# A change to a kernel

A Trainium2 kernel in Tile. Each change is traced through the code before it is run; then its result is given, and at the end why.

## The inputs

From the reference program:

~~~python
D_MODEL = 2048
BATCH = 1
SEQ = 256
DEPTH = 1
DEC_BATCH = 8
DEC_SEQ = 16
PAST_LEN = 512
CHUNK = 64
Q_BLOCK = 128
EPS = 1e-6
MLA_HEADS = 8
Q_LORA = 512
KV_LORA = 512
NOPE_DIM = 128
ROPE_DIM = 64
V_DIM = 128
ROPE_THETA = 10000.0
MLA_SCALE = (NOPE_DIM + ROPE_DIM) ** -0.5
GLA_HEADS = 4
GLA_DK = 128
GLA_DV = 256
GATE_RANK = 16
GATE_TAU = 16.0
MLA_WIDTH = MLA_HEADS * V_DIM
GLA_WIDTH = GLA_HEADS * GLA_DV
MIX_WIDTH = MLA_WIDTH + GLA_WIDTH
IN_SPLITS = (Q_LORA, KV_LORA, ROPE_DIM, GLA_HEADS * GLA_DK, GLA_HEADS * GLA_DK, GLA_WIDTH, GATE_RANK, GLA_WIDTH)
D_IN = Q_LORA + KV_LORA + ROPE_DIM + 2 * GLA_HEADS * GLA_DK + GLA_WIDTH + GATE_RANK + GLA_WIDTH
D_FF = -(-8 * D_MODEL // (3 * 256)) * 256
PLE_DIM = 256
kernel_name = "hybrid_mla_gla_streaming_step"
_drawn_inputs = setup_inputs
def setup_inputs(seed: int = 0) -> dict:
    key = jax.random.key(seed)
    ks = jax.random.split(key, 32)
    def nrm(k, shape, scale):
        return jax.random.normal(k, shape, jnp.float32) * scale
    def gain(k, n):
        return 1.0 + 0.05 * jax.random.normal(k, (DEPTH, n), jnp.float32)
    return {
        "x_prompt": nrm(ks[0], (BATCH, SEQ, D_MODEL), 1.0),
        "x_sample": nrm(ks[1], (DEC_BATCH, DEC_SEQ, D_MODEL), 1.0),
        "cache_ckv": nrm(ks[2], (DEPTH, DEC_BATCH, PAST_LEN, KV_LORA), 1.0),
        "cache_krope": nrm(ks[3], (DEPTH, DEC_BATCH, PAST_LEN, ROPE_DIM), 1.0),
        "state_gla": nrm(ks[4], (DEPTH, DEC_BATCH, GLA_HEADS, GLA_DK, GLA_DV), 2.0),
        "p_prompt": nrm(ks[5], (DEPTH, BATCH, SEQ, PLE_DIM), 1.0),
        "p_sample": nrm(ks[6], (DEPTH, DEC_BATCH, DEC_SEQ, PLE_DIM), 1.0),
        "g_pre_mix": gain(ks[7], D_MODEL),
        "w_in": nrm(ks[8], (DEPTH, D_MODEL, D_IN), D_MODEL ** -0.5),
        "g_q": gain(ks[9], Q_LORA),
        "w_uq": nrm(ks[10], (DEPTH, Q_LORA, MLA_HEADS * (NOPE_DIM + ROPE_DIM)), Q_LORA ** -0.5),
        "w_uk": nrm(ks[11], (DEPTH, KV_LORA, MLA_HEADS, NOPE_DIM), KV_LORA ** -0.5),
        "g_kv": gain(ks[12], KV_LORA),
        "w_ga": nrm(ks[13], (DEPTH, GATE_RANK, GLA_HEADS * GLA_DK), GATE_RANK ** -0.5),
        "b_ga": nrm(ks[14], (DEPTH, GLA_HEADS * GLA_DK), 0.1),
        "w_uv": nrm(ks[15], (DEPTH, KV_LORA, MLA_HEADS, V_DIM), KV_LORA ** -0.5),
        "g_gla": gain(ks[16], GLA_DV),
        "w_out": nrm(ks[17], (DEPTH, MIX_WIDTH, D_MODEL), MIX_WIDTH ** -0.5),
        "g_post_mix": gain(ks[18], D_MODEL),
        "g_pre_ffn": gain(ks[19], D_MODEL),
        "w_gate": nrm(ks[20], (DEPTH, D_MODEL, D_FF), D_MODEL ** -0.5),
        "w_up": nrm(ks[21], (DEPTH, D_MODEL, D_FF), D_MODEL ** -0.5),
        "w_down": nrm(ks[22], (DEPTH, D_FF, D_MODEL), D_FF ** -0.5),
        "g_post_ffn": gain(ks[23], D_MODEL),
        "w_ple": nrm(ks[24], (DEPTH, PLE_DIM, D_MODEL), PLE_DIM ** -0.5),
        "w_ple_gate": nrm(ks[25], (DEPTH, D_MODEL, D_MODEL), D_MODEL ** -0.5),
    }
def setup_inputs(seed=0):
    import zlib
    import numpy as np
    out = dict(_drawn_inputs(seed))
    spreads = {}
    factors = {'g_q': 6.184}
    for name, (base, spread) in spreads.items():
        noise = np.random.default_rng([zlib.crc32(name.encode()), seed]).standard_normal(out[name].shape)
        drawn = base * np.exp(spread * noise) if base else spread * noise
        out[name] = __import__('jax').numpy.asarray(drawn.astype(out[name].dtype))
    for name, factor in factors.items():
        out[name] = (out[name] * factor).astype(out[name].dtype)
    return out
~~~

## The kernel

This version passes the check below. Parts that the changes do not touch are left out, as marked.

~~~python
from contextlib import ExitStack
import numpy as np
import concourse.bass as bass
import concourse.tile as tile
from concourse import mybir
from concourse._compat import with_exitstack
F32 = mybir.dt.float32
F32R = mybir.dt.float32r
AF = mybir.ActivationFunctionType
ALU = mybir.AluOpType
AX = mybir.AxisListType
P = 128
DM = 2048
TP = 256
NB = 8
LB = 16
TS = NB * LB
T = TP + TS
NK = DM // P
PAST = 512
EPS = 1e-6
CKV = 512
NOPE = 128
ROPE = 64
NH = 8
GH = 4
DV = 256
FF = 5632
NFF = FF // P
FGROUPS = (8, 8, 8, 8, 8, 4)
SCALE = float((NOPE + ROPE) ** -0.5)
QG_SCALE = float(128 ** -0.5)
LEVELS = ((64, 32, 16, 8, 4, 2, 1), (64, 32, 16, 8, 4, 2, 1), (8, 4, 2, 1))
LV = (64, 32, 16, 8, 4, 2, 1)
C_ID, C_ONE, C_SW, C_UP, C_US = 0, 128, 256, 384, 512
C_LV = 640
C_SM = C_LV + 64 * len(LV)
C_COS = C_SM + 256
C_SIN = C_COS + T
C_DUP = C_SIN + T
C_DSW = C_DUP + 128
C_PAR = C_DSW + 128
NCST = C_PAR + 2
G_PRE, G_POST, G_FPRE, G_FPOST, G_Q, G_KV, G_GLA = 0, 16, 32, 48, 64, 68, 72
NG = 74
@with_exitstack
def layer(ctx: ExitStack, tc: tile.TileContext, I, O):
    nc = tc.nc
    pe, dve, act, pool, sp = nc.tensor, nc.vector, nc.scalar, nc.gpsimd, nc.sync
    const = ctx.enter_context(tc.tile_pool(name="const", bufs=1))
    stream = ctx.enter_context(tc.tile_pool(name="stream", bufs=3))
    acts = ctx.enter_context(tc.tile_pool(name="acts", bufs=1))
    psum = ctx.enter_context(tc.tile_pool(name="psum", bufs=8, space=bass.MemoryType.PSUM))
    def bank(name):
        return psum.tile([P, 512], F32, name=name, tag="b")
    def load(src, cols, parts=P):
        raw = stream.tile([P, 2048], F32, name="raw", tag="raw")
        sp.dma_start(out=raw[:parts, :cols], in_=src)
        return raw
    def split(raw, cols, step=1024):
        out = []
        for c in range(0, cols, step):
            n = min(step, cols - c)
            h = stream.tile([P, 1024], F32R, name="wh", tag="wh")
            l = stream.tile([P, 1024], F32R, name="wl", tag="wl")
            act.copy(out=h[:, :n], in_=raw[:, c:c + n])
            dve.tensor_tensor(out=l[:, :n], in0=raw[:, c:c + n], in1=h.bitcast(F32)[:, :n], op=ALU.subtract)
            out.append((h, l))
        return out
    def weights(src, cols=2048, step=1024):
        with tc.high_priority(offset=PRIO):
            return split(load(src, cols), cols, step)
    def mm3(out, w, a, start, stop):
        pe.matmul(out, lhsT=w[0], rhs=a[0], start=start, stop=False)
        pe.matmul(out, lhsT=w[0], rhs=a[1], start=False, stop=False)
        pe.matmul(out, lhsT=w[1], rhs=a[0], start=False, stop=stop)
    def at(hl, *idx):
        return hl[0][idx], hl[1][idx]
    def to_hl(hl, idx, src):
        h, l = at(hl, *idx)
        act.copy(out=h, in_=src)
        dve.tensor_tensor(out=l, in0=src, in1=h.bitcast(F32), op=ALU.subtract)
    PRIO = 3000
    gains = const.tile([P, NG], F32, name="gains")
    sp.dma_start(out=gains, in_=I["gains"])
    cst = const.tile([P, NCST], F32, name="cst")
    epst = const.tile([P, 3], F32, name="epst")
# ... lines 88 to 90 left out
    ident = cst[:, C_ID:C_ID + P]
    ones = cst[:, C_ONE:C_ONE + P]
    def g(col, n=0):
        return gains[:, col + n:col + n + 1]
    def rstd(out, total, n, logscale=False):
        act.activation(out=out, in_=total, func=AF.Ln, scale=1.0 / n, bias=epst[:, 0:1])
        if logscale:
            act.activation(out=out, in_=out, func=AF.Exp, scale=-0.5, bias=epst[:, 2:3])
        else:
            act.activation(out=out, in_=out, func=AF.Exp, scale=-0.5)
    def col_sums(src, width, name):
        ps = bank(name)
        pe.matmul(ps[:, :width], lhsT=ones, rhs=src, start=True, stop=True)
        return ps[:, :width]
    def act_pair(name):
        h = acts.tile([P, NK, T], F32R, name=name + "h", tag="ah")
        l = acts.tile([P, NK, T], F32R, name=name + "l", tag="al")
        return h, l
    def gemm(out, subs, a, nk, m=P, per=8):
        for k in range(nk):
            w = subs[k // per]
            c = (k % per) * m
            mm3(out, at(w, slice(None), slice(c, c + m)), at(a, slice(None), k), k == 0, k == nk - 1)
    def gemm_group(srcs, a, name):
        banks = [bank(f"{name}{n}") for n in range(4)]
        for c in range(4):
# ... lines 117 to 121 left out
            for k, n in order:
                w = subs[k // per]
                col = (k % per) * 512 + n * P
                kk = 4 * c + k
                mm3(banks[n][:, :T], at(w, slice(None), slice(col, col + P)), at(a, slice(None), kk),
                    kk == 0, kk == NK - 1)
        return [b[:, :T] for b in banks]
    mla_stack = ExitStack()
    mla = mla_stack.enter_context(tc.tile_pool(name="mla", bufs=1))
    gla_stack = ExitStack()
    gla = gla_stack.enter_context(tc.tile_pool(name="gla", bufs=1))
    def tmp(pl, shape=(P, 512), bufs=6):
        return pl.tile(list(shape), F32, name="tmp", tag="tmp", bufs=bufs)
    a = act_pair("a")
    rx = mla.tile([P, T], F32, name="rx")
    ssx = mla.tile([P, T], F32, name="ssx")
    for c in range(4):
        with tc.high_priority(offset=PRIO):
            xr = load(I["xT"][:, 4 * c:4 * c + 4, :], 4 * T)
        for j in range(4):
            k = 4 * c + j
            xk = xr[:, j * T:(j + 1) * T]
            act.activation(out=a[0][:, k], in_=xk, func=AF.Copy, scale=g(G_PRE, k))
            dve.scalar_tensor_tensor(out=a[1][:, k], in0=xk, scalar=g(G_PRE, k), in1=a[0][:, k].bitcast(F32),
                                     op0=ALU.mult, op1=ALU.subtract)
            if k == 0:
                act.activation(out=ssx, in_=xk, func=AF.Square)
            else:
                sq = tmp(gla)
                act.activation(out=sq[:, :T], in_=xk, func=AF.Square)
                pool.tensor_tensor(out=ssx, in0=ssx, in1=sq[:, :T], op=ALU.add)
        if c == 0:
            sp.dma_start(out=cst, in_=I["cst"])
    rstd(rx, col_sums(ssx, T, "sx"), DM)
    win = iter(range(29))
    def win_tile(name, m=P):
        if m == P:
            subs = weights(I["win"][next(win)])
            ps = bank(name)
            gemm(ps[:, :T], subs, a, NK)
        else:
            subs = weights(I["wmisc"], NK * m, 8 * m)
            ps = bank(name)
            gemm(ps[:m, :T], subs, a, NK, m=m)
        return ps
    qg = gla.tile([P, 3, GH, P], F32, name="qg")
    kg = gla.tile([P, 3, GH, P], F32, name="kg")
    rx3 = rx.rearrange("p (c t) -> p c t", c=3)
    for h, ps in enumerate(gemm_group(I["wqg"], a, "qg")):
        dve.scalar_tensor_tensor(out=qg[:, :, h, :], in0=ps.rearrange("p (c t) -> p c t", c=3), scalar=QG_SCALE,
                                 in1=rx3, op0=ALU.mult, op1=ALU.mult)
    wga = mla.tile([P, 512], F32, name="wga")
    sp.dma_start(out=wga[64:81], in_=I["wga"])
    misc = win_tile("misc", 80)
    kr = mla.tile([64, T], F32, name="kr")
    dve.tensor_tensor(out=kr, in0=misc[0:64, :T], in1=rx[0:64], op=ALU.mult)
    glr = mla.tile([P, T], F32, name="glr")
    dve.memset(glr[64:96], 1.0)
    dve.tensor_tensor(out=glr[64:80], in0=misc[64:80, :T], in1=rx[64:80], op=ALU.mult)
    for h in range(GH):
        ps = win_tile("kg")
        dve.tensor_tensor(out=kg[:, :, h, :], in0=ps[:, :T].rearrange("p (c t) -> p c t", c=3), in1=rx3, op=ALU.mult)
    bc = gla.tile([P, 3, GH, P], F32, name="bc")
    for c in range(3):
        pz = bank("pz")
        pe.matmul(pz, lhsT=glr[64:81, c * P:(c + 1) * P], rhs=wga[64:81], start=True, stop=True)
        e = tmp(gla)
        act.activation(out=e, in_=pz, func=AF.Abs)
        act.activation(out=e, in_=e, func=AF.Exp, scale=-1.0)
        act.activation(out=e, in_=e, func=AF.Ln, bias=epst[:, 1:2])
        la = tmp(gla)
        dve.scalar_tensor_tensor(out=la, in0=pz, scalar=0.0, in1=e, op0=ALU.min, op1=ALU.subtract)
        pb = bank("pb")
        u = cst[:, C_UP:C_UP + P] if c < 2 else cst[:, C_US:C_US + P]
        for h in range(GH):
            pe.matmul(pb[:, h * P:(h + 1) * P], lhsT=la[:, h * P:(h + 1) * P], rhs=u, start=True, stop=True)
        act.copy(out=bc[:, c].rearrange("p h t -> p (h t)"), in_=pb)
    at_ = []
    for c in range(3):
        q2, k2, b2 = (x[:, c].rearrange("p h t -> p (h t)") for x in (qg, kg, bc))
        att = gla.tile([P, GH, P], F32, name="att", tag="att", bufs=3)
        pd = bank("pd")
        for h in range(GH):
            pe.matmul(pd[:, h * P:(h + 1) * P], lhsT=kg[:, c, h, :], rhs=qg[:, c, h, :], start=True, stop=True)
        dve.tensor_tensor(out=att, in0=pd.rearrange("p (h t) -> p h t", h=GH),
                          in1=ident.unsqueeze(1).broadcast_to([P, GH, P]), op=ALU.mult)
        for m in LEVELS[c]:
            nb = 512 // (2 * m)
            d = tmp(gla)
            d3 = d.rearrange("p (x s) -> p x s", s=2 * m)
            b3 = b2.rearrange("p (x s) -> p x s", s=2 * m)
            dve.tensor_tensor(out=d3, in0=b3, in1=b3[:, :, m - 1:m].broadcast_to([P, nb, 2 * m]), op=ALU.subtract)
            act.activation(out=d3[:, :, :m], in_=d3[:, :, :m], func=AF.Exp, scale=-1.0)
            act.activation(out=d3[:, :, m:], in_=d3[:, :, m:], func=AF.Exp)
            ke = tmp(gla)
            dve.tensor_tensor(out=ke, in0=k2, in1=d, op=ALU.mult)
            qe = tmp(gla)
            dve.tensor_tensor(out=qe[:, :256].rearrange("p (x s) -> p x s", s=m),
                              in0=q2.rearrange("p (x s) -> p x s", s=2 * m)[:, :, m:], in1=d3[:, :, m:], op=ALU.mult)
            pl = bank("pl")
            for h in range(GH):
                pe.matmul(pl[:, h * 64:(h + 1) * 64], lhsT=ke[:, h * P:(h + 1) * P], rhs=qe[:, h * 64:(h + 1) * 64],
                          start=True, stop=True)
            lm = cst[:, C_LV + 64 * LV.index(m):C_LV + 64 * LV.index(m) + 64]
            mk = tmp(gla)
            dve.tensor_tensor(out=mk[:, :256].rearrange("p (h t) -> p h t", h=GH),
                              in0=pl[:, :256].rearrange("p (h t) -> p h t", h=GH),
                              in1=lm.unsqueeze(1).broadcast_to([P, GH, 64]), op=ALU.mult)
            a3 = att.rearrange("p h (x s) -> p (h x) s", s=2 * m)[:, :, m:]
            dve.tensor_tensor(out=a3, in0=a3, in1=mk[:, :256].rearrange("p (x s) -> p x s", s=m), op=ALU.add)
        at_.append(att)
    vt = gla.tile([P, 3, GH * DV], F32, name="vt")
    for j in range(8):
        ps = win_tile("v")
        zv = tmp(gla)
        dve.tensor_tensor(out=zv[:, :T], in0=ps[:, :T], in1=rx, op=ALU.mult)
        pt = bank("pt")
        for c in range(3):
            pe.transpose(out=pt[:, c * P:(c + 1) * P], in_=zv[:, c * P:(c + 1) * P], identity=ident)
        act.copy(out=vt[:, :, j * P:(j + 1) * P], in_=pt[:, :T].rearrange("p (c v) -> p c v", c=3))
    def norm4(name, gcol, logscale):
        z = mla.tile([P, 4, T], F32, name=name)
        ss = mla.tile([P, T], F32, name=name + "s", tag="ss", bufs=2)
        for n in range(4):
            ps = win_tile(name)
            dve.tensor_tensor(out=z[:, n], in0=ps[:, :T], in1=rx, op=ALU.mult)
            if n == 0:
                act.activation(out=ss, in_=z[:, n], func=AF.Square)
            else:
                sq = tmp(gla)
                act.activation(out=sq[:, :T], in_=z[:, n], func=AF.Square)
                dve.tensor_tensor(out=ss, in0=ss, in1=sq[:, :T], op=ALU.add)
        rstd(ss, col_sums(ss, T, name + "p"), 512, logscale)
        for n in range(4):
            dve.scalar_tensor_tensor(out=z[:, n], in0=z[:, n], scalar=g(gcol, n), in1=ss, op0=ALU.mult, op1=ALU.mult)
        return z
    ckv = norm4("ckv", G_KV, False)
    sp.dma_start(out=O["ckvT"].rearrange("(n p) t -> p n t", p=P), in_=ckv)
    cqn = norm4("cq", G_Q, True)
    cos, sin = cst[:, C_COS:C_COS + T], cst[:, C_SIN:C_SIN + T]
    krd = mla.tile([P, T], F32, name="krd")
    pdup, psw = bank("pdup"), bank("psw")
    pe.matmul(pdup[:, :T], lhsT=cst[0:64, C_DUP:C_DUP + P], rhs=kr, start=True, stop=True)
    pe.matmul(psw[:, :T], lhsT=cst[0:64, C_DSW:C_DSW + P], rhs=kr, start=True, stop=True)
    kt2 = tmp(gla)
    dve.tensor_tensor(out=krd, in0=pdup[:, :T], in1=cos, op=ALU.mult)
    dve.tensor_tensor(out=kt2[:, :T], in0=psw[:, :T], in1=sin, op=ALU.mult)
    dve.tensor_tensor(out=krd, in0=krd, in1=kt2[:, :T], op=ALU.add)
    sp.dma_start(out=O["krT"], in_=krd[0:64])
    og = gla.tile([P, GH, 2, T], F32, name="og")
    s1 = gla.tile([P, GH, DV], F32, name="s1")
    def decayed_keys(c, last):
        d = tmp(gla)
        d3 = d.rearrange("p (x s) -> p x s", s=last)
        b3 = bc[:, c].rearrange("p h t -> p (h t)").rearrange("p (x s) -> p x s", s=last)
        dve.tensor_tensor(out=d3, in0=b3[:, :, last - 1:last].broadcast_to([P, 512 // last, last]), in1=b3,
                          op=ALU.subtract)
        act.activation(out=d, in_=d, func=AF.Exp)
        dve.tensor_tensor(out=d, in0=d, in1=kg[:, c].rearrange("p h t -> p (h t)"), op=ALU.mult)
        pk = bank("pk")
        for h in range(GH):
            pe.transpose(out=pk[:, h * P:(h + 1) * P], in_=d[:, h * P:(h + 1) * P], identity=ident)
        return pk
    def scaled_queries(c):
        qe = gla.tile([P, GH, P], F32, name="qeb", tag="qeb", bufs=1)
        act.activation(out=qe, in_=bc[:, c], func=AF.Exp)
        dve.tensor_tensor(out=qe, in0=qe, in1=qg[:, c], op=ALU.mult)
        return qe
    def outputs(c, po):
        sl = slice(c * P, (c + 1) * P)
        sq = tmp(gla)
        s3 = sq.rearrange("p (h t) -> p h t", h=GH)
        s4 = tmp(gla)
        for i in range(2):
            o4 = po[i].rearrange("p (h v t) -> p h v t", h=2, v=2)
            oi = og[:, 2 * i:2 * i + 2, :, sl]
            act.copy(out=oi, in_=o4)
            act.activation(out=s4, in_=po[i], func=AF.Square)
            q4 = s4.rearrange("p (h v t) -> p h v t", h=2, v=2)
            dve.tensor_tensor(out=s3[:, 2 * i:2 * i + 2], in0=q4[:, :, 0], in1=q4[:, :, 1], op=ALU.add)
        ro = tmp(gla)
        rstd(ro, col_sums(sq, 512, "so"), DV)
        r3 = ro.rearrange("p (h t) -> p h t", h=GH)
        for v in range(2):
            dve.scalar_tensor_tensor(out=og[:, :, v, sl], in0=og[:, :, v, sl], scalar=g(G_GLA, v), in1=r3,
                                     op0=ALU.mult, op1=ALU.mult)
    for c in range(2):
        if c == 1:
            qe = scaled_queries(1)
        po = []
        for i in range(2):
            pb = bank("po")
            for j in range(4):
                h, v = 2 * i + j // 2, j % 2
                o = pb[:, j * P:(j + 1) * P]
                col = h * DV + v * P
                pe.matmul(o, lhsT=vt[:, c, col:col + P], rhs=at_[c][:, h, :], start=True, stop=c == 0)
                if c == 1:
                    pe.matmul(o, lhsT=s1[:, h, v * P:(v + 1) * P], rhs=qe[:, h, :], start=False, stop=True)
            po.append(pb)
        outputs(c, po)
        pk = decayed_keys(c, P)
        kd = tmp(gla)
        act.copy(out=kd, in_=pk)
        for i in range(2):
            pst = bank("pst")
            for h in (2 * i, 2 * i + 1):
                pe.matmul(pst[:, (h % 2) * DV:(h % 2 + 1) * DV], lhsT=kd[:, h * P:(h + 1) * P],
                          rhs=vt[:, c, h * DV:(h + 1) * DV], start=True, stop=True)
            if c == 0:
                act.copy(out=s1[:, 2 * i:2 * i + 2], in_=pst.rearrange("p (h v) -> p h v", h=2))
            else:
                if i == 0:
                    eb = gla.tile([P, GH], F32, name="eb")
                    act.activation(out=eb, in_=bc[:, 1, :, P - 1], func=AF.Exp)
                for h in (2 * i, 2 * i + 1):
                    dve.scalar_tensor_tensor(out=s1[:, h], in0=s1[:, h], scalar=eb[:, h:h + 1],
                                             in1=pst[:, (h % 2) * DV:(h % 2 + 1) * DV], op0=ALU.mult, op1=ALU.add)
    sp.dma_start(out=O["gla_p"].rearrange("h d v -> d h v"), in_=s1)
    qe = scaled_queries(2)
    pk = decayed_keys(2, LB)
    kde, kdo = tmp(gla), tmp(gla)
    act.activation(out=kde, in_=pk, func=AF.Copy, scale=cst[:, C_PAR:C_PAR + 1])
    act.activation(out=kdo, in_=pk, func=AF.Copy, scale=cst[:, C_PAR + 1:C_PAR + 2])
    ebs = gla.tile([P, GH, NB], F32, name="ebs")
    act.activation(out=ebs, in_=bc[:, 2].rearrange("p h (b t) -> p h b t", t=LB)[:, :, :, LB - 1], func=AF.Exp)
    po = []
    for i in range(2):
        pb = bank("po")
        po.append(pb)
        for h in (2 * i, 2 * i + 1):
            s0 = gla.tile([P, NB, DV], F32, name="s0")
            sp.dma_start(out=s0, in_=I["state"][:, h].rearrange("b d v -> d b v"))
            for v in range(2):
                j = 2 * (h % 2) + v
                o = pb[:, j * P:(j + 1) * P]
                col = h * DV + v * P
                pe.matmul(o, lhsT=vt[:, 2, col:col + P], rhs=at_[2][:, h, :], start=True, stop=False)
                for b in range(NB):
                    pe.matmul(o[:, b * LB:(b + 1) * LB], lhsT=s0[:, b, v * P:(v + 1) * P],
                              rhs=qe[:, h, b * LB:(b + 1) * LB], start=False, stop=b == NB - 1)
            for b2 in range(NB // 2):
                pst = bank("pst")
                rows = slice(32 * b2, 32 * b2 + 32)
                for e in range(2):
                    kd = (kde, kdo)[e]
                    pe.matmul(pst[:, e * DV:(e + 1) * DV], lhsT=kd[rows, h * P:(h + 1) * P],
                              rhs=vt[rows, 2, h * DV:(h + 1) * DV], start=True, stop=True)
                for e in range(2):
                    b = 2 * b2 + e
                    dve.scalar_tensor_tensor(out=s0[:, b], in0=s0[:, b], scalar=ebs[:, h, b:b + 1],
                                             in1=pst[:, e * DV:(e + 1) * DV], op0=ALU.mult, op1=ALU.add)
            sp.dma_start(out=O["gla_s"][:, h].rearrange("b d v -> d b v"), in_=s0)
    outputs(2, po)
    for j in range(8):
        ps = win_tile("r")
        z = tmp(gla)
        dve.tensor_tensor(out=z[:, :T], in0=ps[:, :T], in1=rx, op=ALU.mult)
        act.activation(out=z[:, :T], in_=z[:, :T], func=AF.Silu)
        oj = og[:, j // 2, j % 2]
        dve.tensor_tensor(out=oj, in0=oj, in1=z[:, :T], op=ALU.mult)
    mix = act_pair("mix")
    for j in range(8):
        to_hl(mix, (slice(None), 8 + j), og[:, j // 2, j % 2])
    gla_stack.close()
    at_stack = ExitStack()
    att = at_stack.enter_context(tc.tile_pool(name="attn", bufs=1, reuse_waits="tile"))
    ap_stack = ExitStack()
    att_p = ap_stack.enter_context(tc.tile_pool(name="attp", bufs=1, reuse_waits="tile"))
    cqh = att_p.tile([P, 4, T], F32R, name="cqh")
    cql = att_p.tile([P, 4, T], F32R, name="cql")
    ckh = att_p.tile([P, 4, TP], F32R, name="ckh")
    ckl = att_p.tile([P, 4, TP], F32R, name="ckl")
    for n in range(4):
        to_hl((cqh, cql), (slice(None), n), cqn[:, n])
    for n in range(4):
        to_hl((ckh, ckl), (slice(None), n), ckv[:, n, :TP])
    pt = bank("pt")
    for n in range(4):
        pe.transpose(out=pt[:, n * P:(n + 1) * P], in_=ckv[:, n, TP:], identity=ident)
    ckn = att.tile([P, CKV], F32, name="ckn")
    act.copy(out=ckn, in_=pt)
    qn = att_p.tile([P, NH, TP], F32, name="qn")
    qns = att.tile([P, NH, TS], F32, name="qns")
    qrp = att_p.tile([P, NH, TP], F32, name="qrp")
    pool.memset(qrp, 0.0)
    qrs = att.tile([P, NB, NH, LB], F32, name="qrs")
    dve.memset(qrs, 0.0)
    for cch in range(3):
        for s, w in enumerate(weights(I["wuq"][cch])):
            for n in range(2):
                nt = 4 * cch + 2 * s + n
                ps = bank("uq")
                for k in range(4):
                    col = (4 * n + k) * P
                    mm3(ps[:, :T], at(w, slice(None), slice(col, col + P)), (cqh[:, k], cql[:, k]), k == 0, k == 3)
                if nt < NH:
                    act.copy(out=qn[:, nt], in_=ps[:, :TP])
                    act.copy(out=qns[:, nt], in_=ps[:, TP:T])
                    continue
                j = nt - NH
                qr = tmp(att_p, (P, T), 3)
                act.copy(out=qr[:, :T], in_=ps[:, :T])
                psw = bank("psw")
                pe.matmul(psw[:, :T], lhsT=cst[:, C_SW:C_SW + P], rhs=qr[:, :T], start=True, stop=True)
                q2 = tmp(att_p, (P, T), 3)
                dve.tensor_tensor(out=q2[:, :T], in0=psw[:, :T], in1=sin, op=ALU.mult)
                q1 = tmp(att_p, (P, T), 3)
                dve.tensor_tensor(out=q1[:, :T], in0=qr[:, :T], in1=cos, op=ALU.mult)
                for e in range(2):
                    rows = slice(64 * e, 64 * e + 64)
                    dve.tensor_tensor(out=qrp[rows, 2 * j + e], in0=q1[rows, :TP], in1=q2[rows, :TP], op=ALU.add)
                    dve.tensor_tensor(out=qrs[rows, :, 2 * j + e, :],
                                      in0=q1[rows, TP:T].rearrange("p (b t) -> p b t", t=LB),
                                      in1=q2[rows, TP:T].rearrange("p (b t) -> p b t", t=LB), op=ALU.add)
    smask = cst[:, C_SM:C_SM + 256]
    for hp in range(4):
# ... lines 439 to 442 left out
        kn = att_p.tile([P, 2, TP], F32, name="kn", tag="kn", bufs=2)
# ... lines 444 to 450 left out
        vp = att_p.tile([P, 2, 2 * P], F32, name="vp", tag="vp", bufs=2)
# ... lines 452 to 460 left out
        dve.tensor_copy(out=vp, in_=pv.rearrange("p (c d) -> p c d", c=2))
        pa, pb = bank("pa"), bank("pb")
        for n in range(2):
            h = 2 * hp + n
            oa, ob = pa[:, n * P:(n + 1) * P], pb[:, n * TP:(n + 1) * TP]
            pe.matmul(oa, lhsT=qn[:, h, :P], rhs=kn[:, n, :P], start=True, stop=False)
            pe.matmul(oa, lhsT=qrp[:, h, :P], rhs=krd[:, :P], start=False, stop=True)
            pe.matmul(ob, lhsT=qn[:, h, P:TP], rhs=kn[:, n, :], start=True, stop=False)
            pe.matmul(ob, lhsT=qrp[:, h, P:TP], rhs=krd[:, :TP], start=False, stop=True)
        s = att_p.tile([P, 2, 3 * P], F32, name="s", tag="s", bufs=2)
        views = ((s[:, :, :P], pa[:, :256].rearrange("p (n t) -> p n t", n=2), smask[:, P:], P),
                 (s[:, :, P:], pb.rearrange("p (n t) -> p n t", n=2), smask, TP))
        st = att_p.tile([P, 2, 2, 2], F32, name="st", tag="st", bufs=2)
        for i, (sv, pv_, mv, n) in enumerate(views):
            dve.tensor_tensor(out=sv, in0=pv_, in1=mv.unsqueeze(1).broadcast_to([P, 2, n]), op=ALU.add)
            dve.tensor_reduce(out=st[:, 0, i], in_=sv, op=ALU.max, axis=AX.X)
            dve.tensor_tensor(out=sv, in0=sv, in1=st[:, 0, i].unsqueeze(2).broadcast_to([P, 2, n]), op=ALU.subtract)
        act.activation(out=s, in_=s, func=AF.Exp)
        for i, (sv, _, _, n) in enumerate(views):
            dve.tensor_reduce(out=st[:, 1, i], in_=sv, op=ALU.add, axis=AX.X)
        dve.reciprocal(out=st[:, 1], in_=st[:, 1])
        for i, (sv, _, _, n) in enumerate(views):
            dve.tensor_tensor(out=sv, in0=sv, in1=st[:, 1, i].unsqueeze(2).broadcast_to([P, 2, n]), op=ALU.mult)
        pT = att_p.tile([P, 2, 3, P], F32, name="pT", tag="pT", bufs=2)
        for n in range(2):
            ptr = bank("ptr")
            for j in range(3):
                pe.transpose(out=ptr[:, j * P:(j + 1) * P], in_=s[:, n, j * P:(j + 1) * P], identity=ident)
            act.copy(out=pT[:, n], in_=ptr[:, :3 * P].rearrange("p (j q) -> p j q", j=3))
        po = bank("po")
        for n in range(2):
            vn = slice(n * P, (n + 1) * P)
            o = po[:, n * TP:n * TP + P]
            pe.matmul(o, lhsT=vp[:, 0, vn], rhs=pT[:, n, 0], start=True, stop=True)
            o = po[:, n * TP + P:(n + 1) * TP]
            pe.matmul(o, lhsT=vp[:, 0, vn], rhs=pT[:, n, 1], start=True, stop=False)
            pe.matmul(o, lhsT=vp[:, 1, vn], rhs=pT[:, n, 2], start=False, stop=True)
        to_hl(mix, (slice(None), slice(2 * hp, 2 * hp + 2), slice(0, TP)), po.rearrange("p (n t) -> p n t", n=2))
    ap_stack.close()
    ap_stack = ExitStack()
    att_p = ap_stack.enter_context(tc.tile_pool(name="atts", bufs=1, reuse_waits="tile"))
    ql = att_p.tile([P, 4, NB, NH, LB], F32, name="ql")
    for cch in range(2):
        with tc.high_priority(offset=PRIO):
            w = load(I["wukT"][cch], 2048)
        for n in range(4):
            h = 4 * cch + n
            ps = bank("pql")
            for j in range(4):
                pe.matmul(ps[:, j * P:(j + 1) * P], lhsT=w[:, (4 * n + j) * P:(4 * n + j + 1) * P], rhs=qns[:, h],
                          start=True, stop=True)
            for j in range(4):
                (act.copy if j % 2 else dve.tensor_copy)(
                    out=ql[:, j, :, h, :], in_=ps[:, j * P:(j + 1) * P].rearrange("p (b t) -> p b t", b=NB))
    ol = att_p.tile([P, 4, NH, NB, LB], F32, name="ol")
    NKEY = PAST + LB
    HK = NKEY // 2
    for b in range(NB):
        keys = att_p.tile([P, 5, NKEY], F32, name="keys", tag="keys", bufs=2)
# ... lines 520 to 524 left out
        vals = stream.tile([P, 4, CKV], F32, name="raw", tag="raw")
# ... lines 526 to 534 left out
        st = att_p.tile([P, 8], F32, name="st2", tag="st2", bufs=2)
        dve.tensor_reduce(out=st[:, 0:1], in_=sc[0][:, :HK], op=ALU.max, axis=AX.X)
        dve.tensor_reduce(out=st[:, 1:2], in_=sc[1][:, :HK], op=ALU.max, axis=AX.X)
        dve.tensor_reduce(out=st[:, 2:3], in_=st[:, 0:2], op=ALU.max, axis=AX.X, negate=True)
        p = att_p.tile([P, 5 * P], F32, name="p", tag="p", bufs=2)
        dve.memset(p[:, PAST:], 0.0)
        for n, (dst, src) in enumerate(((p[:, :HK], sc[0][:, :HK]), (p[:, HK:PAST], sc[1][:, :PAST - HK]),
                                        (p[:, PAST + b * LB:PAST + (b + 1) * LB], sc[1][:, PAST - HK:HK]))):
            act.activation(out=dst, in_=src, func=AF.Exp, bias=st[:, 2:3], accum_out=st[:, 3 + n:4 + n])
        dve.tensor_reduce(out=st[:, 6:7], in_=st[:, 3:6], op=ALU.add, axis=AX.X)
        dve.reciprocal(out=st[:, 6:7], in_=st[:, 6:7])
        dve.tensor_scalar(out=p, in0=p, scalar1=st[:, 6:7], scalar2=None, op0=ALU.mult)
        ptr, ptn = bank("ptr"), bank("ptn")
        for j in range(4):
            pe.transpose(out=ptr[:, j * P:(j + 1) * P], in_=p[:, j * P:(j + 1) * P], identity=ident)
        pe.transpose(out=ptn[:, :P], in_=p[:, PAST:], identity=ident)
        pT = att_p.tile([P, 5, P], F32, name="pT2", tag="pT2", bufs=2)
        dve.tensor_copy(out=pT[:, 0:4], in_=ptr.rearrange("p (j q) -> p j q", j=4))
        act.copy(out=pT[:, 4], in_=ptn[:, :P])
        po = bank("pol")
        for j in range(4):
            o = po[:, j * P:(j + 1) * P]
            for k in range(4):
                pe.matmul(o, lhsT=vals[:, k, j * P:(j + 1) * P], rhs=pT[:, k], start=k == 0, stop=False)
            pe.matmul(o, lhsT=ckn[:, j * P:(j + 1) * P], rhs=pT[:, 4], start=False, stop=True)
        for j in range(4):
            (act.copy if j % 2 else dve.tensor_copy)(
                out=ol[:, j, :, b, :], in_=po[:, j * P:(j + 1) * P].rearrange("p (h t) -> p h t", h=NH))
    for cch in range(2):
        with tc.high_priority(offset=PRIO):
            w = load(I["wuv"][cch], 2048)
        ps = bank("puv")
# ... lines 567 to 574 left out
    ffn = ctx.enter_context(tc.tile_pool(name="ffn", bufs=1, reuse_waits="tile"))
    hh = ffn.tile([P, NK, T], F32, name="hh")
    sp.dma_start(out=hh, in_=I["xT"])
    acc = ffn.tile([P, NK, T], F32, name="acc")
    def sq_add(ss, src, first):
        if first:
            act.activation(out=ss, in_=src, func=AF.Square)
        else:
            q = tmp(ffn, (P, T), 6)
            act.activation(out=q, in_=src, func=AF.Square)
            dve.tensor_tensor(out=ss, in0=ss, in1=q, op=ALU.add)
    sm = ffn.tile([P, T], F32, name="sm", tag="sm", bufs=2)
    for n in range(NK):
        ps = bank("mix")[:, :T]
        gemm(ps, weights(I["wout"][n]), mix, NK)
        dve.tensor_copy(out=acc[:, n], in_=ps)
        sq_add(sm, acc[:, n], n == 0)
    def residual(ss, gcol):
        rstd(ss, col_sums(ss, T, "sr"), DM)
        for n in range(NK):
            t = tmp(ffn, (P, T), 6)
            dve.scalar_tensor_tensor(out=t, in0=acc[:, n], scalar=g(gcol, n), in1=ss, op0=ALU.mult, op1=ALU.mult)
            dve.tensor_tensor(out=hh[:, n], in0=hh[:, n], in1=t, op=ALU.add)
            yield n
    f = act_pair("f")
    sf = ffn.tile([P, T], F32, name="sf", tag="sm", bufs=2)
    for n in residual(sm, G_POST):
# ... lines 602 to 606 left out
        else:
            q = tmp(ffn, (P, T), 6)
            act.activation(out=q, in_=hh[:, n], func=AF.Square)
            pool.tensor_tensor(out=sf, in0=sf, in1=q, op=ALU.add)
    rf = ffn.tile([P, T], F32, name="rf")
    first = gemm_group(I["wgu0"], f, "gu")
    rstd(rf, col_sums(sf, T, "sfp"), DM)
    def gated(pg, pu):
        z = tmp(ffn, (P, T), 6)
        dve.tensor_tensor(out=z, in0=pg, in1=rf, op=ALU.mult)
        act.activation(out=z, in_=z, func=AF.Silu)
        y = tmp(ffn, (P, T), 6)
        dve.tensor_tensor(out=y, in0=pu, in1=rf, op=ALU.mult)
        dve.tensor_tensor(out=z, in0=z, in1=y, op=ALU.mult)
        h = ffn.tile([P, T], F32R, name="sh", tag="sh", bufs=10)
        l = ffn.tile([P, T], F32R, name="sl", tag="sl", bufs=10)
        act.copy(out=h, in_=z)
        dve.tensor_tensor(out=l, in0=z, in1=h.bitcast(F32), op=ALU.subtract)
        return h, l
    def gate_up(j):
        if j < 2:
            return gated(first[j], first[2 + j])
        ps = []
        for i in range(2):
            pb = bank("gu")[:, :T]
            gemm(pb, weights(I["wgu"][2 * (j - 2) + i]), f, NK)
            ps.append(pb)
        return gated(*ps)
    sd = ffn.tile([P, T], F32, name="sd", tag="sm", bufs=2)
    todo = list(range(NFF))
# ... lines 637 to 658 left out
    ph = ffn.tile([P, 2, T], F32R, name="ph")
    pl = ffn.tile([P, 2, T], F32R, name="pl")
    pT = load(I["pT"], 2 * T)[:, :2 * T].rearrange("p (k t) -> p k t", k=2)
    for k in range(2):
        to_hl((ph, pl), (slice(None), k), pT[:, k])
    for n in residual(sd, G_FPOST):
        to_hl(h2, (slice(None), n), hh[:, n])
    emb = [ffn.tile([P, T], F32, name="emb", tag="sh" if n % 2 else "sl", bufs=10) for n in range(NK)]
    for c in range(2):
        for s, w in enumerate(weights(I["wple"][c])):
            for n in range(4):
                ps = bank("ple")[:, :T]
                for k in range(2):
                    col = (2 * n + k) * P
                    mm3(ps, at(w, slice(None), slice(col, col + P)), (ph[:, k], pl[:, k]), k == 0, k == 1)
                act.copy(out=emb[8 * c + 4 * s + n], in_=ps)
    first = gemm_group(I["wpg0"], h2, "pg")
    for n in range(NK):
        if n < 4:
            ps = first[n]
        else:
            ps = bank("pg")[:, :T]
            gemm(ps, weights(I["wpg"][n - 4]), h2, NK)
        z = tmp(ffn, (P, T), 6)
        act.activation(out=z, in_=ps, func=AF.Sigmoid)
        dve.tensor_tensor(out=z, in0=z, in1=emb[n], op=ALU.mult)
        dve.tensor_tensor(out=z, in0=z, in1=hh[:, n], op=ALU.add)
        sp.dma_start(out=O["yT"][n * P:(n + 1) * P, :], in_=z)
def _by_out(w):
    k, n = w.shape
    return np.ascontiguousarray(w.reshape(k // P, P, n // P, P).transpose(2, 1, 0, 3)).reshape(n // P, P, k)
def _by_k(w):
    return np.ascontiguousarray(w.reshape(4, 4, P, 512).transpose(0, 2, 1, 3)).reshape(4, P, 2048)
def _packed(w, per):
    t = _by_out(w)
    n, _, k = t.shape
    return np.ascontiguousarray(t.reshape(n // per, per, P, k).transpose(0, 2, 1, 3)).reshape(n // per, P, per * k)
def _constants():
    c = np.zeros((P, NCST), np.float32)
# ... lines 698 to 717 left out
    pos = np.concatenate([np.arange(TP), np.tile(PAST + np.arange(LB), NB)]).astype(np.float32)
# ... lines 719 to 724 left out
    c[:, C_PAR + 1] = (i // LB) % 2 == 1
    return c
def kernel(**inputs):
    import concourse.bacc as bacc
# ... lines 729 to 769 left out
    at = 0
# ... lines 771 to 775 left out
    feeds, I, O = {}, {}, {}
    for name, v in arrays.items():
        v = np.ascontiguousarray(v)
        feeds[f"in_{name}"] = v
        I[name] = nc.dram_tensor(f"in_{name}", v.shape, mybir.dt.from_np(v.dtype), kind="ExternalInput").ap()
    for name, shape in outs.items():
        O[name] = nc.dram_tensor(f"out_{name}", shape, F32, kind="ExternalOutput").ap()
# ... lines 783 to 785 left out
    y, c, k = (np.asarray(r[f"out_{n}"]).T for n in ("yT", "ckvT", "krT"))
    return (
        np.ascontiguousarray(y[:TP]).reshape(1, TP, DM),
        np.ascontiguousarray(y[TP:]).reshape(NB, LB, DM),
# ... lines 790 to 797 left out
~~~

## The check

Each version is built for the chip and then run in the instruction-level simulator with its race detector on. The run must end, and the outputs must be finite and agree with the reference within bounds. A version can fail by a data race, a semaphore race, a deadlock, NaN or inf, wrong values, a read of memory that it has not written, or a refusal by the build. The simulator fills memory that was never written with NaN and refuses most reads of bytes that still belong to an earlier tile. Tile gives a tile its slot at its first write; tiles of one tag take their slots in the order in which the code first writes them, while other ready work may be reordered; a deadlock over slots is found when the kernel is built.

## Change 1, to the kernel above

~~~diff
--- before.py
+++ after.py
@@ -50,9 +50,9 @@
     const = ctx.enter_context(tc.tile_pool(name="const", bufs=1))
     stream = ctx.enter_context(tc.tile_pool(name="stream", bufs=3))
     acts = ctx.enter_context(tc.tile_pool(name="acts", bufs=1))
-    psum = ctx.enter_context(tc.tile_pool(name="psum", bufs=8, space=bass.MemoryType.PSUM))
-    def bank(name):
-        return psum.tile([P, 512], F32, name=name, tag="b")
+    psum = ctx.enter_context(tc.tile_pool(name="psum", bufs=4, space=bass.MemoryType.PSUM))
+    def bank(name, tag="g"):
+        return psum.tile([P, 512], F32, name=name, tag=tag)
     def load(src, cols, parts=P):
         raw = stream.tile([P, 2048], F32, name="raw", tag="raw")
         sp.dma_start(out=raw[:parts, :cols], in_=src)
@@ -132,6 +132,8 @@
     gla = gla_stack.enter_context(tc.tile_pool(name="gla", bufs=1))
     def tmp(pl, shape=(P, 512), bufs=6):
         return pl.tile(list(shape), F32, name="tmp", tag="tmp", bufs=bufs)
+    def ev():
+        return gla.tile([P, T], F32, name="ev", tag="ev", bufs=2)
     a = act_pair("a")
     rx = mla.tile([P, T], F32, name="rx")
     ssx = mla.tile([P, T], F32, name="ssx")
@@ -183,7 +185,7 @@
         dve.tensor_tensor(out=kg[:, :, h, :], in0=ps[:, :T].rearrange("p (c t) -> p c t", c=3), in1=rx3, op=ALU.mult)
     bc = gla.tile([P, 3, GH, P], F32, name="bc")
     for c in range(3):
-        pz = bank("pz")
+        pz = bank("pz", "s")
         pe.matmul(pz, lhsT=glr[64:81, c * P:(c + 1) * P], rhs=wga[64:81], start=True, stop=True)
         e = tmp(gla)
         act.activation(out=e, in_=pz, func=AF.Abs)
@@ -191,7 +193,7 @@
         act.activation(out=e, in_=e, func=AF.Ln, bias=epst[:, 1:2])
         la = tmp(gla)
         dve.scalar_tensor_tensor(out=la, in0=pz, scalar=0.0, in1=e, op0=ALU.min, op1=ALU.subtract)
-        pb = bank("pb")
+        pb = bank("pb", "s")
         u = cst[:, C_UP:C_UP + P] if c < 2 else cst[:, C_US:C_US + P]
         for h in range(GH):
             pe.matmul(pb[:, h * P:(h + 1) * P], lhsT=la[:, h * P:(h + 1) * P], rhs=u, start=True, stop=True)
@@ -200,7 +202,7 @@
     for c in range(3):
         q2, k2, b2 = (x[:, c].rearrange("p h t -> p (h t)") for x in (qg, kg, bc))
         att = gla.tile([P, GH, P], F32, name="att", tag="att", bufs=3)
-        pd = bank("pd")
+        pd = bank("pd", "s")
         for h in range(GH):
             pe.matmul(pd[:, h * P:(h + 1) * P], lhsT=kg[:, c, h, :], rhs=qg[:, c, h, :], start=True, stop=True)
         dve.tensor_tensor(out=att, in0=pd.rearrange("p (h t) -> p h t", h=GH),
@@ -218,7 +220,7 @@
             qe = tmp(gla)
             dve.tensor_tensor(out=qe[:, :256].rearrange("p (x s) -> p x s", s=m),
                               in0=q2.rearrange("p (x s) -> p x s", s=2 * m)[:, :, m:], in1=d3[:, :, m:], op=ALU.mult)
-            pl = bank("pl")
+            pl = bank("pl", "s")
             for h in range(GH):
                 pe.matmul(pl[:, h * 64:(h + 1) * 64], lhsT=ke[:, h * P:(h + 1) * P], rhs=qe[:, h * 64:(h + 1) * 64],
                           start=True, stop=True)
@@ -233,9 +235,9 @@
     vt = gla.tile([P, 3, GH * DV], F32, name="vt")
     for j in range(8):
         ps = win_tile("v")
-        zv = tmp(gla)
+        zv = ev()
         dve.tensor_tensor(out=zv[:, :T], in0=ps[:, :T], in1=rx, op=ALU.mult)
-        pt = bank("pt")
+        pt = bank("pt", "s")
         for c in range(3):
             pe.transpose(out=pt[:, c * P:(c + 1) * P], in_=zv[:, c * P:(c + 1) * P], identity=ident)
         act.copy(out=vt[:, :, j * P:(j + 1) * P], in_=pt[:, :T].rearrange("p (c v) -> p c v", c=3))
@@ -248,7 +250,7 @@
             if n == 0:
                 act.activation(out=ss, in_=z[:, n], func=AF.Square)
             else:
-                sq = tmp(gla)
+                sq = ev()
                 act.activation(out=sq[:, :T], in_=z[:, n], func=AF.Square)
                 dve.tensor_tensor(out=ss, in0=ss, in1=sq[:, :T], op=ALU.add)
         rstd(ss, col_sums(ss, T, name + "p"), 512, logscale)
@@ -260,7 +262,7 @@
     cqn = norm4("cq", G_Q, True)
     cos, sin = cst[:, C_COS:C_COS + T], cst[:, C_SIN:C_SIN + T]
     krd = mla.tile([P, T], F32, name="krd")
-    pdup, psw = bank("pdup"), bank("psw")
+    pdup, psw = bank("pdup", "s"), bank("psw", "s")
     pe.matmul(pdup[:, :T], lhsT=cst[0:64, C_DUP:C_DUP + P], rhs=kr, start=True, stop=True)
     pe.matmul(psw[:, :T], lhsT=cst[0:64, C_DSW:C_DSW + P], rhs=kr, start=True, stop=True)
     kt2 = tmp(gla)
@@ -278,7 +280,7 @@
                           op=ALU.subtract)
         act.activation(out=d, in_=d, func=AF.Exp)
         dve.tensor_tensor(out=d, in0=d, in1=kg[:, c].rearrange("p h t -> p (h t)"), op=ALU.mult)
-        pk = bank("pk")
+        pk = bank("pk", "s")
         for h in range(GH):
             pe.transpose(out=pk[:, h * P:(h + 1) * P], in_=d[:, h * P:(h + 1) * P], identity=ident)
         return pk
@@ -310,7 +312,7 @@
             qe = scaled_queries(1)
         po = []
         for i in range(2):
-            pb = bank("po")
+            pb = bank("po", "s")
             for j in range(4):
                 h, v = 2 * i + j // 2, j % 2
                 o = pb[:, j * P:(j + 1) * P]
@@ -324,7 +326,7 @@
         kd = tmp(gla)
         act.copy(out=kd, in_=pk)
         for i in range(2):
-            pst = bank("pst")
+            pst = bank("pst", "s")
             for h in (2 * i, 2 * i + 1):
                 pe.matmul(pst[:, (h % 2) * DV:(h % 2 + 1) * DV], lhsT=kd[:, h * P:(h + 1) * P],
                           rhs=vt[:, c, h * DV:(h + 1) * DV], start=True, stop=True)
@@ -347,7 +349,7 @@
     act.activation(out=ebs, in_=bc[:, 2].rearrange("p h (b t) -> p h b t", t=LB)[:, :, :, LB - 1], func=AF.Exp)
     po = []
     for i in range(2):
-        pb = bank("po")
+        pb = bank("po", "s")
         po.append(pb)
         for h in (2 * i, 2 * i + 1):
             s0 = gla.tile([P, NB, DV], F32, name="s0")
@@ -361,7 +363,7 @@
                     pe.matmul(o[:, b * LB:(b + 1) * LB], lhsT=s0[:, b, v * P:(v + 1) * P],
                               rhs=qe[:, h, b * LB:(b + 1) * LB], start=False, stop=b == NB - 1)
             for b2 in range(NB // 2):
-                pst = bank("pst")
+                pst = bank("pst", "s")
                 rows = slice(32 * b2, 32 * b2 + 32)
                 for e in range(2):
                     kd = (kde, kdo)[e]
@@ -375,7 +377,7 @@
     outputs(2, po)
     for j in range(8):
         ps = win_tile("r")
-        z = tmp(gla)
+        z = ev()
         dve.tensor_tensor(out=z[:, :T], in0=ps[:, :T], in1=rx, op=ALU.mult)
         act.activation(out=z[:, :T], in_=z[:, :T], func=AF.Silu)
         oj = og[:, j // 2, j % 2]
@@ -396,7 +398,7 @@
         to_hl((cqh, cql), (slice(None), n), cqn[:, n])
     for n in range(4):
         to_hl((ckh, ckl), (slice(None), n), ckv[:, n, :TP])
-    pt = bank("pt")
+    pt = bank("pt", "s")
     for n in range(4):
         pe.transpose(out=pt[:, n * P:(n + 1) * P], in_=ckv[:, n, TP:], identity=ident)
     ckn = att.tile([P, CKV], F32, name="ckn")
@@ -422,7 +424,7 @@
                 j = nt - NH
                 qr = tmp(att_p, (P, T), 3)
                 act.copy(out=qr[:, :T], in_=ps[:, :T])
-                psw = bank("psw")
+                psw = bank("psw", "s")
                 pe.matmul(psw[:, :T], lhsT=cst[:, C_SW:C_SW + P], rhs=qr[:, :T], start=True, stop=True)
                 q2 = tmp(att_p, (P, T), 3)
                 dve.tensor_tensor(out=q2[:, :T], in0=psw[:, :T], in1=sin, op=ALU.mult)
@@ -483,11 +485,11 @@
             dve.tensor_tensor(out=sv, in0=sv, in1=st[:, 1, i].unsqueeze(2).broadcast_to([P, 2, n]), op=ALU.mult)
         pT = att_p.tile([P, 2, 3, P], F32, name="pT", tag="pT", bufs=2)
         for n in range(2):
-            ptr = bank("ptr")
+            ptr = bank("ptr", "s")
             for j in range(3):
                 pe.transpose(out=ptr[:, j * P:(j + 1) * P], in_=s[:, n, j * P:(j + 1) * P], identity=ident)
             act.copy(out=pT[:, n], in_=ptr[:, :3 * P].rearrange("p (j q) -> p j q", j=3))
-        po = bank("po")
+        po = bank("po", "s")
         for n in range(2):
             vn = slice(n * P, (n + 1) * P)
             o = po[:, n * TP:n * TP + P]
@@ -505,7 +507,7 @@
             w = load(I["wukT"][cch], 2048)
         for n in range(4):
             h = 4 * cch + n
-            ps = bank("pql")
+            ps = bank("pql", "s")
             for j in range(4):
                 pe.matmul(ps[:, j * P:(j + 1) * P], lhsT=w[:, (4 * n + j) * P:(4 * n + j + 1) * P], rhs=qns[:, h],
                           start=True, stop=True)
@@ -544,14 +546,14 @@
         dve.tensor_reduce(out=st[:, 6:7], in_=st[:, 3:6], op=ALU.add, axis=AX.X)
         dve.reciprocal(out=st[:, 6:7], in_=st[:, 6:7])
         dve.tensor_scalar(out=p, in0=p, scalar1=st[:, 6:7], scalar2=None, op0=ALU.mult)
-        ptr, ptn = bank("ptr"), bank("ptn")
+        ptr, ptn = bank("ptr", "s"), bank("ptn", "s")
         for j in range(4):
             pe.transpose(out=ptr[:, j * P:(j + 1) * P], in_=p[:, j * P:(j + 1) * P], identity=ident)
         pe.transpose(out=ptn[:, :P], in_=p[:, PAST:], identity=ident)
         pT = att_p.tile([P, 5, P], F32, name="pT2", tag="pT2", bufs=2)
         dve.tensor_copy(out=pT[:, 0:4], in_=ptr.rearrange("p (j q) -> p j q", j=4))
         act.copy(out=pT[:, 4], in_=ptn[:, :P])
-        po = bank("pol")
+        po = bank("pol", "s")
         for j in range(4):
             o = po[:, j * P:(j + 1) * P]
             for k in range(4):
~~~

### Trace

1. The diff in order.
 - PSUM pool: `bufs=8` with one tag "b" becomes `bufs=4`; `bank(name, tag="g")` now serves two tags, "g" and "s".
 - New `ev()`: gla pool, tag "ev", [P, T] F32, `bufs=2`.
 - Gate loop: `pz` and `pb` go to "s". Level loop: `pd` and `pl` go to "s".
 - V loop: `zv` goes to `ev()`, `pt` to "s". `norm4`: `sq` goes to `ev()`.
 - Rope of keys: `pdup`, `psw` go to "s".
 - GLA: `pk`, both `po`, both `pst` go to "s". R loop: `z` goes to `ev()`.
 - Attention: `pt`, `psw`, `ptr`, `po`, `pql`, `ptr`/`ptn`, `pol` go to "s".
 - Unchanged and so on "g" by default: `col_sums`, `gemm_group`, `win_tile`, `uq`, `pa`/`pb` in the `hp` loop, `puv`, `mix`, `gu`, `ple`, `pg`.

2. PSUM space. Each bank tile is 512 * 4 = 2048 bytes, one bank. Two tags at 4 slots make 8 banks, which is what the Trainium skill gives per partition. The sum is exact and fits. No two live tiles share a bank, so collisions and cleared accumulation bits are no new concern.

3. SBUF space. `ev` adds 2 * 384 * 4 = 3072 bytes to gla, so the total at the gla peak is worth adding.
 - const: gains 296, cst (2370 columns) 9480, epst 12; about 9856 after rounding each up to 32.
 - stream: raw 3 * 8192 = 24576, wh 12288, wl 12288; 49152.
 - acts: ah and al 24576 each; 49152.
 - mla: rx, ssx, kr, glr, krd 5 * 1536 = 7680, wga 2048, z twice 12288, ss 3072; 25088.
 - gla: qg, kg, bc, att 24576; vt, tmp, og 36864; s1 4096; qeb 2048; s0 8192; eb and ebs 160; ev 3072; 79008.
 - Sum: 212256. The usable size is about 208 KiB, so about 600 bytes remain. With every small tile rounded to 128 bytes the sum is 212608, still below. Lines 88 to 90 are left out; on the printed lines the kernel fits.

4. `ev()` uses. Do the shapes and orders hold? `zv[:, :T]`, `sq[:, :T]` and `z[:, :T]` all stay within T = 384 columns. In the v loop, `zv` is written by `dve.tensor_tensor`, read by three transposes, and released; trip 2 reuses the slot of trip 0 after them. In `norm4` and the r loop, each tile is written in full before its read by DVE, which is its last reader. Never more than one is needed at once, so two slots cannot block. All uses come before `gla_stack.close()`.

5. Start of the kernel on "g". `rstd(rx, col_sums(ssx, T, "sx"), DM)` is first: `sx` takes slot 1. `gemm_group(I["wqg"], ...)` then wants four: qg0 to qg2 take the other three, and qg3 wants the slot of `sx`. Its release needs only the Ln read in `rstd`, which depends on nothing in the group. Does rx need any qg bank? No. qg0 to qg3 are then read with `rx3`, already produced. This place is free of a cycle because the sum comes before the group.

6. Gates and levels on "s". Per `c`, `pz` is read by Abs and by the `la` op, then `pb` is written and copied out. At most two live per trip; each release depends on its own readers. `pd` and `pl` have one DVE reader each. No cycle.

7. GLA on "s". For c = 0: two `po` banks, read in `outputs`, whose `col_sums(sq, 512, "so")` draws from "g", where no earlier bank waits on it. Then `pk`, copied to `kd`, then `pst` twice. For the sample part: `po` i = 0 stays held until `outputs(2, po)`; `pst` for h = 0, 1 rotates through the remaining three slots, each freed by its two DVE updates; then `po` i = 1 takes a slot, and the `pst` tiles of h = 2, 3 rotate through two. The `pst` release needs `s0` and `ebs`, and no later "s" tile. Peak hold is two, so it progresses.

8. Attention. In `hp`, `pa` and `pb` are on "g"; lines 439 to 460 are left out and hold other banks, on which nothing is claimed. `ptr` and `po` on "s" are each drained by a copy or `to_hl`. In the sample loop, `ptr`, `ptn`, `pol` are at most three at a time, drained by copies that need no later "s" tile. `pql` is drained by copies. Nothing blocks on the printed lines.

9. FFN entry. The code order is
 `first = gemm_group(I["wgu0"], f, "gu")`
 `rstd(rf, col_sums(sf, T, "sfp"), DM)`.
 In `gemm_group`, `banks = [bank(f"{name}{n}") for n in range(4)]` takes tag "g", four tiles, all of them written there through `mm3(banks[n][:, :T], ...)`, and returned still live. Lines 117 to 121 are left out, but the return hands over the four accumulated banks unread. With four "g" slots, gu0 to gu3 now hold every one.
 Next, `col_sums` does `ps = bank(name)`, also "g": `sfp` is the fifth tile. Its matmul is its first write and so needs a slot, freed only once one of gu0 to gu3 has been read for the last time.

10. Who reads gu0 to gu3? `gate_up(j)` for j < 2 calls `gated(first[j], first[2 + j])`. There `dve.tensor_tensor(out=z, in0=pg, in1=rf, ...)` and `in0=pu, in1=rf` are the reads, and both take `rf`. `rf` is written only by `rstd` from the `sfp` bank: the Ln activation reads `total`, which is `ps[:, :T]`. So the release of gu0 needs rf, rf needs sfp, and sfp needs the release of gu0. The cycle is closed.

11. Could reordering open it? If `sfp` were written before gu3, it would have a slot. But tiles of one tag get first written in code order, and all four gu tiles come before `sfp`. Matmuls of the group depend on `f` and weights only, so nothing stops them taking the slots. Older "mix" and "sr" tiles release on their own and give at most the four slots in all. Before the change the tag had eight slots: 4 held plus 1 for `sfp`, so the cycle could not form.

12. Remaining places. `gemm_group(I["wpg0"], h2, "pg")` also fills "g", but `first[0]` is read by a Sigmoid with no bank in between, so bank 5 for n = 4 gets a slot. The lines 637 to 658 for the down projection are left out.

13. Weighing. Space fits, the "ev" tiles are sound, and no new unordered access or unwritten read was found. The cycle of steps 9 to 11 holds on every schedule, because it follows from the code order of first writes and four slots. A deadlock over slots is found at build time, so it should be met before any run. The forecast is a deadlock.

Verdict before the run: it deadlocks (chance of passing: 3 in 100).

### Result

The version deadlocked.

~~~text
DeadlockException: Deadlock detected!
Tile raw_6020 (needed by I-6021, InstDMACopy from kernel.py::58) is waiting for a slot of tag 'raw' (without tag= or offset=, a tile's tag is its name) of pool 'stream' (bufs=3); all of that tag's slots are held by raw_5823, raw_5892, raw_5951.
Tile sfp_5738 (needed by I-5739, InstMatmult from kernel.py::103) is waiting for a slot of tag 'g' of pool 'psum' (bufs=4); all of that tag's slots are held by gu0_5494, gu1_5495, gu2_5496, gu3_5497.
Tile wh_5829 (needed by I-5831, InstTensorCopy from kernel.py::66) is waiting for a slot of tag 'wh' (without tag= or offset=, a tile's tag is its name) of pool 'stream' (bufs=3); all of that tag's slots are held by wh_5766, wh_5770, wh_5825.
If the tiles on a line above must be live at the same time, raise bufs= for their tag or give some of them another tag.
  line 785, in kernel: with tile.TileContext(nc, schedule_with_timeline_sim=True) as tc:
~~~

## Trying a fix

Steps 9 to 11 found this: sfp_5738, needed by I-5739 (line 103), is the fifth tile of tag 'g' (bufs=4), held by gu0_5494 to gu3_5497. The raw and wh lines are likely weights queued behind it. `col_sums` needs a slot outside that tag.

~~~diff
--- before.py
+++ after.py
@@ -100,5 +100,5 @@
             act.activation(out=out, in_=out, func=AF.Exp, scale=-0.5)
     def col_sums(src, width, name):
-        ps = bank(name)
+        ps = bank(name, "s")
         pe.matmul(ps[:, :width], lhsT=ones, rhs=src, start=True, stop=True)
         return ps[:, :width]
~~~

With `sfp` on "s", `rf` can be produced while gu0 to gu3 hold "g", so `gated` can free them. Every sum moves: `so` and the two `po` banks take at most three of four slots, and the Ln in `rstd` frees each sum without a later "s" tile. PSUM stays at eight banks and SBUF is unchanged. The left-out bank users, above all lines 637 to 658, are the remaining risk; a pass is likely. Chance of passing: 90 in 100.

The patched version passed the check.

The run confirms that `sfp` on "s" lets the build finish and the values agree; the patched version was not run on a chip. The patch cures the fault and keeps both tags. What it gives up is that `so` now shares four slots with the `po` banks, where it drew from "g" before. The try only inferred why the raw and wh tiles wait. It also rested on left-out lines: whether their bank users, above all lines 637 to 658, would block could be judged only by the run. The printed lines show no other place to mend.

## Why change 1 failed

A tile waits for its first write until a slot of its tag is released, so a sum that the readers of a group depend on must not draw from the group's tag after the group has taken all its slots. The rule comes from the message and the code. Before the change one tag had eight slots, so four held banks left room for the sum.

On a chip. The build stops while the instructions are being ordered, so no program exists and nothing reaches a chip.

The trace in hindsight. The forecast was right, and steps 9 to 11 decided it. The patched version leaves `ev` unchanged and passed, so the space doubt of step 3, whose margin was an estimate, is settled. Step 8 rested on left-out lines, as it said, and step 9 on the unseen middle of `gemm_group`; the message settles the latter, and the pass shows that no deadlock hid behind the first in the former.

To carry over. When a tag is left with fewer slots, as by a split, find each group that holds every slot of its tag, and check that nothing its readers need draws a later tile from that same tag, helpers with a default tag included.
